# A change to a kernel

A Trainium2 kernel in Tile. Each change is traced through the code before it is run; then its result is given, and at the end why.

## The inputs

From the reference program:

~~~python
D_MODEL = 1024
BATCH = 1
SEQ = 1024
DEPTH = 1
CHUNK = 64
CONV_WIDTH = D_MODEL
CONV_GROUPS = 16
CONV_K = 3
LRU_WIDTH = D_MODEL
LRU_HEADS = 16
LRU_HEAD_DIM = LRU_WIDTH // LRU_HEADS
LRU_CONV_K = 4
LRU_C = 8.0
D_FF = ((-(-8 * D_MODEL // 3)) + 255) // 256 * 256
RMS_EPS = 1e-6
IN_WIDTHS = (CONV_WIDTH, CONV_WIDTH, CONV_WIDTH, LRU_WIDTH, LRU_WIDTH, D_MODEL, D_MODEL)
IN_TOTAL = sum(IN_WIDTHS)
SPLIT_POINTS = tuple(int(v) for v in np.cumsum(IN_WIDTHS)[:-1])
kernel_name = "hybrid_shortconv_rglru_gated_merge"
_drawn_inputs = setup_inputs
def setup_inputs(seed: int = 0) -> dict:
    key = jax.random.key(seed)
    ks = jax.random.split(key, 24)
    f32 = jnp.float32
    nrm = lambda k, shape, fan_in: jax.random.normal(k, shape, f32) * (fan_in ** -0.5)
    x = jax.random.normal(ks[0], (BATCH, SEQ, D_MODEL), f32)
    ln1_g = 1.0 + 0.02 * jax.random.normal(ks[1], (DEPTH, D_MODEL), f32)
    w_in = nrm(ks[2], (DEPTH, D_MODEL, IN_TOTAL), D_MODEL)
    conv_a_w = nrm(ks[3], (DEPTH, CONV_K, CONV_WIDTH), CONV_K)
    conv_b_w = nrm(ks[4], (DEPTH, LRU_CONV_K, LRU_WIDTH), LRU_CONV_K)
    conv_b_b = 0.02 * jax.random.normal(ks[5], (DEPTH, LRU_WIDTH), f32)
    lru_wa = nrm(ks[6], (DEPTH, LRU_HEADS, LRU_HEAD_DIM, LRU_HEAD_DIM), LRU_HEAD_DIM)
    lru_ba = 0.02 * jax.random.normal(ks[7], (DEPTH, LRU_WIDTH), f32)
    lru_wx = nrm(ks[8], (DEPTH, LRU_HEADS, LRU_HEAD_DIM, LRU_HEAD_DIM), LRU_HEAD_DIM)
    lru_bx = 0.02 * jax.random.normal(ks[9], (DEPTH, LRU_WIDTH), f32)
    u = jax.random.uniform(ks[10], (DEPTH, LRU_WIDTH), f32, 0.9, 0.999)
    s = u ** (1.0 / LRU_C)
    lru_lambda = jnp.log(s) - jnp.log1p(-s)
    w_out_a = nrm(ks[11], (DEPTH, CONV_WIDTH, D_MODEL), CONV_WIDTH)
    w_out_b = nrm(ks[12], (DEPTH, LRU_WIDTH, D_MODEL), LRU_WIDTH)
    gate_bias = 0.02 * jax.random.normal(ks[13], (DEPTH, 2, D_MODEL), f32)
    w_o = nrm(ks[14], (DEPTH, D_MODEL, D_MODEL), D_MODEL)
    ln2_g = 1.0 + 0.02 * jax.random.normal(ks[15], (DEPTH, D_MODEL), f32)
    w_ffn_gate = nrm(ks[16], (DEPTH, D_MODEL, D_FF), D_MODEL)
    w_ffn_up = nrm(ks[17], (DEPTH, D_MODEL, D_FF), D_MODEL)
    w_ffn_down = nrm(ks[18], (DEPTH, D_FF, D_MODEL), D_FF)
    final_g = 1.0 + 0.02 * jax.random.normal(ks[19], (D_MODEL,), f32)
    return {"x": x, "ln1_g": ln1_g, "w_in": w_in, "conv_a_w": conv_a_w,
            "conv_b_w": conv_b_w, "conv_b_b": conv_b_b, "lru_wa": lru_wa,
            "lru_ba": lru_ba, "lru_wx": lru_wx, "lru_bx": lru_bx,
            "lru_lambda": lru_lambda, "w_out_a": w_out_a, "w_out_b": w_out_b,
            "gate_bias": gate_bias, "w_o": w_o, "ln2_g": ln2_g,
            "w_ffn_gate": w_ffn_gate, "w_ffn_up": w_ffn_up,
            "w_ffn_down": w_ffn_down, "final_g": final_g}
def setup_inputs(seed=0):
    import zlib
    import numpy as np
    out = dict(_drawn_inputs(seed))
    spreads = {}
    factors = {'ln1_g': 2.743,
     'lru_ba': 59.662,
     'lru_bx': 54.703,
     'gate_bias': 8.0,
     'ln2_g': 12.072,
     'final_g': 8.047,
     'conv_b_b': 4.791}
    for name, (base, spread) in spreads.items():
        noise = np.random.default_rng([zlib.crc32(name.encode()), seed]).standard_normal(out[name].shape)
        drawn = base * np.exp(spread * noise) if base else spread * noise
        out[name] = __import__('jax').numpy.asarray(drawn.astype(out[name].dtype))
    for name, factor in factors.items():
        out[name] = (out[name] * factor).astype(out[name].dtype)
    return out
~~~

## The kernel

This version passes the check below.

~~~python
from collections import deque
from contextlib import ExitStack
import concourse.bass as bass
import concourse.tile as tile
from concourse import mybir
from concourse._compat import with_exitstack
from concourse.masks import make_identity
F32 = mybir.dt.float32
F32R = mybir.dt.float32r
AF = mybir.ActivationFunctionType
ALU = mybir.AluOpType
P = 128
T = 1024
D = 1024
KT = D // P
HN = 512
H0, H1 = slice(0, HN), slice(HN, T)
NFF = 22
EPS = 1e-6
NF, NW, NRAW, NSUM, NS, NT = 28, 6, 6, 3, 5, 10
LEAD = 5
PRIO = 400
GROUPS = ((0, 3), (3, 3), (6, 3))
LAST = 18
PIECES = ((0, 512), (512, 256), (768, 256))
V_CA, V_CB, V_CBB, V_BA, V_BX, V_LAM = 0, 24, 56, 64, 72, 80
V_GA, V_GB, V_G1, V_G2, V_GF = 88, 96, 104, 112, 120
NV = 128
PRODS = {
    "P1": ("A11", "B11", "a", True),
    "P5": ("S1", "T1", "c", True),
    "P6": ("S2", "T2", "b", False),
    "P2": ("A12", "B21", "a", False),
    "P7": ("S3", "T3", "b", False),
    "P4": ("A22", "T4", "b", False),
    "P3": ("S4", "B22", "c", False),
}
FORMS = ("B11", "T1", "T2", "B21", "T3", "T4", "B22")
@with_exitstack
def trunk(ctx: ExitStack, tc: tile.TileContext, xT, w_first, w_std, w_more, w_in, w_ob, w_oa, w_o, w_gu, wd0, wd1, wd2, w_dl,
          lru, vec, out):
    nc = tc.nc
    cp = ctx.enter_context(tc.tile_pool(name="cp", bufs=1))
    sb = ctx.enter_context(tc.tile_pool(name="sb", bufs=1))
    dr = ctx.enter_context(tc.tile_pool(name="dr", bufs=1, space=bass.MemoryType.DRAM))
    pp = ctx.enter_context(tc.tile_pool(name="pp", bufs=2, space=bass.MemoryType.PSUM))
    cnt = [0]
    def nm(s):
        cnt[0] += 1
        return f"{s}{cnt[0]}"
    def form(s):
        return sb.tile([P, 2, HN], F32R, tag="f", name=nm(s), bufs=NF)
    def wide(s, dt=F32):
        return sb.tile([P, T], dt, tag="f", name=nm(s), bufs=NF)
    def wtile(s):
        return sb.tile([P, 2, HN], F32R, tag="w", name=nm(s), bufs=NW)
    def raw_t(s):
        return sb.tile([P, HN], F32, tag="raw", name=nm(s), bufs=NRAW)
    def sum_t(s, dt=F32):
        return sb.tile([P, HN], dt, tag="sum", name=nm(s), bufs=NSUM)
    pool = {"s": tc.tile_pool(name="lp", bufs=1)}
    pool["now"] = pool["s"].__enter__()
    def second_pool():
        tick(1000)
        pool["s"].__exit__(None, None, None)
        pool["now"] = ctx.enter_context(tc.tile_pool(name="vp", bufs=1))
        pool["late"] = True
    def half(s, dt=F32):
        if "late" in pool:
            return sum_t(s, dt)
        return pool["now"].tile([P, HN], dt, tag="s", name=nm(s), bufs=NS)
    def late_t(s):
        return pool["now"].tile([P, T], F32, tag="v", name=nm(s), bufs=2)
    def tt(s):
        return sb.tile([P, T], F32, tag="t", name=nm(s), bufs=NT)
    def bank(tag):
        return pp.tile([P, HN], F32, tag=tag, name=nm("ps" + tag), bufs=2)
    sc = cp.tile([P, NV], F32, name="sc")
    nc.gpsimd.dma_start(sc, vec)
    ones_r = cp.tile([P, P], F32R, name="ones_r")
    nc.vector.memset(ones_r.bitcast(F32), 1.0)
    epst = cp.tile([P, 1], F32, name="epst")
    nc.vector.memset(epst, EPS)
    def col(base, c):
        return sc[:, base + c : base + c + 1]
    def split(src, hi, lo):
        nc.scalar.activation(hi, src, AF.Copy)
        nc.vector.tensor_sub(lo, src, hi.bitcast(F32))
    def split_w(src, s, n=HN):
        w = wtile(s)
        split(src, w[:, 0, :n], w[:, 1, :n])
        return w
    def mm(o, l, r, start, stop):
        nc.tensor.matmul(o, lhsT=l, rhs=r, start=start, stop=stop, skip_group_check=True)
    def sum_split(S, banks, tile_of):
        for h, b in zip((H0, H1), banks):
            hi, lo = tile_of("shi"), tile_of("slo")
            split(S[:, h], hi, lo)
            for i, s in enumerate((lo, hi)):
                mm(b, ones_r, s, i == 0, i == 1)
    def rstd(pst, R, v, y):
        n = pst.shape[-1]
        if n > 256:
            nc.scalar.activation(y, pst, AF.Ln, scale=1.0 / D, bias=epst[:, 0:1])
            nc.scalar.activation(y, y, AF.Exp, scale=-0.5)
        else:
            nc.scalar.activation(y, pst, AF.Sqrt, scale=1.0 / D, bias=epst[:, 0:1])
        nc.vector.tensor_scalar(v, pst, 1.0 / D, EPS, op0=ALU.mult, op1=ALU.add)
        if n <= 256:
            nc.vector.reciprocal(y, y)
        nc.vector.tensor_mul(v, v, y)
        nc.vector.scalar_tensor_tensor(v, v, -0.5, y, op0=ALU.mult, op1=ALU.mult)
        nc.vector.scalar_tensor_tensor(R, v, 1.5, y, op0=ALU.add, op1=ALU.mult)
    def form_steps(y, F, qs):
        def keep(n, q, src):
            f = form(n.lower())
            split(src, f[:, 0, :], f[:, 1, :])
            F[n][q] = f
        def b11(q):
            a, b = y[2 * q], y[2 * q + 1]
            keep("B11", q, a[:, H0])
            nc.vector.tensor_sub(a[:, H0], a[:, H0], a[:, H1])
        def b21(q):
            a, b = y[2 * q], y[2 * q + 1]
            keep("B21", q, b[:, H0])
            nc.vector.tensor_sub(b[:, H0], b[:, H0], a[:, H0])
        def t2(q):
            a, b = y[2 * q], y[2 * q + 1]
            nc.vector.tensor_add(a[:, H0], b[:, H1], a[:, H0])
            keep("T2", q, a[:, H0])
        def t1(q):
            keep("T1", q, y[2 * q][:, H0])
        def t3(q):
            a, b = y[2 * q], y[2 * q + 1]
            nc.vector.tensor_sub(a[:, H1], a[:, H1], b[:, H1])
            keep("T3", q, a[:, H1])
        def t4(q):
            keep("T4", q, y[2 * q + 1][:, H0])
        def b22(q):
            keep("B22", q, y[2 * q + 1][:, H1])
        return [[lambda q=q, f=f: f(q) for q in qs] for f in (b11, t1, t2, b21, t3, t4, b22)]
    seq = []
    class Pair:
        def __init__(self, w, F, nk, ev, c11=None):
            self.w, self.F, self.nk, self.ev, self.c11 = w, F, nk, ev, c11
            self.wf = {}
            self.raw = None
            self.classic = self.lone = False
            self.banks = {}
            self.before, self.after = {}, {}
    def add_stage(pairs, late=False):
        for i, p in enumerate(pairs):
            plist.append(p)
            full = [(p, x, 0, p.nk) for x in ("P1", "P5", "P6", "P2", "P7")]
            prev = add_stage.prev
            end = [] if prev is None else [(prev, x, 0, prev.nk) for x in ("P4", "P3")]
            if late and i < 2:
                p.classic, p.lone = True, i == 0
                part = [(p, x, 0, p.nk - 1) for x in ("P1", "P5", "P6")]
                if i == 0:
                    seq.extend(part[:2] + end[:1] + part[2:] + end[1:])
                else:
                    seq.extend(part)
                    for o in pairs[:2]:
                        seq.extend((o, x, o.nk - 1, o.nk) for x in ("P1", "P5", "P6"))
                    a, b = ([(o, x, 0, o.nk) for x in ("P2", "P7")] for o in pairs[:2])
                    seq.extend(a + b[:1] + end + b[1:])
            elif end:
                seq.extend(full[:2] + end[:1] + full[2:3] + end[1:] + full[3:])
            else:
                seq.extend(full)
            add_stage.prev = p
    add_stage.prev = None
    plist = []
    def end_stages():
        seq.extend((add_stage.prev, x, 0, add_stage.prev.nk) for x in ("P4", "P3"))
    def load_w(p):
        if p.raw is not None:
            return
        p.raw, p.sums = {}, {}
        order = ("A11", "A21", "A22", "A12") if p.lone else ("A11", "A22", "A21", "A12")
        for n in order:
            i = ("A11", "A12", "A21", "A22").index(n)
            p.raw[n] = raw_t("raw")
            nc.sync.dma_start(p.raw[n][:, : p.nk * P], p.w[:, i].rearrange("p k m -> p (k m)"))
    def left_form(p, x):
        n = PRODS[x][0]
        if n in p.wf:
            return
        c = p.nk * P
        load_w(p)
        if n == "A11" and p is not plist[-1]:
            load_w(plist[plist.index(p) + 1])
        r, s = p.raw, p.sums
        def add(t, a, b, n=n):
            nc.vector.tensor_add(t[:, :c], a[:, :c], b[:, :c])
            s[n] = t
        if n == "S1":
            add(sum_t("s"), r["A21"], r["A22"])
        if n == "S2":
            add(s["S1"], s["S1"], r["A11"])
        if n == "S4":
            add(s["S2"], s["S2"], r["A12"])
        if n == ("S2" if p.lone else "S3"):
            add(sum_t("s"), r["A11"], r["A21"], "S3")
        p.wf[n] = split_w((s[n] if n in s else r[n])[:, :c], "w" + n.lower(), c)
    bg = deque()
    def tick(n=1):
        for _ in range(n):
            if bg:
                bg.popleft()()
    def product(p, x, k0, k1):
        wn, bn, tag, opens = PRODS[x]
        if tag not in p.banks:
            p.banks[tag] = bank(tag)
        b, w = p.banks[tag], p.wf[wn]
        for k in range(k0, k1):
            f = p.F[bn][k]
            for n, (i, j) in enumerate(((1, 0), (0, 1), (0, 0))):
                mm(b, w[:, i, k * P : (k + 1) * P], f[:, j, :],
                   (opens or p.classic and x == "P6") and k == 0 and n == 0, k == p.nk - 1 and n == 2)
    def read_banks(p, x):
        b = p.banks
        if x == "P1":
            p.t = tt("ca"), tt("cb")
            if p.classic:
                nc.scalar.activation(p.t[1][:, H0], b["a"], AF.Copy)
            else:
                b["b"] = bank("b")
                nc.scalar.activation(b["b"], b["a"], AF.Copy, scale=-1.0)
        t0, t1 = p.t
        if x == "P5" and not p.classic:
            nc.scalar.activation(t1[:, H1], b["c"], AF.Copy)
        if x == "P6":
            if p.classic:
                nc.vector.tensor_sub(t0[:, H1], b["b"], t1[:, H0])
            else:
                nc.scalar.activation(t0[:, H1], b["b"], AF.Copy)
        if x == "P2":
            if p.c11:
                p.c11(0, t0[:, H0], b["a"])
            else:
                nc.scalar.activation(t0[:, H0], b["a"], AF.Copy)
        if x == "P7":
            if p.classic:
                nc.vector.tensor_sub(t1[:, H1], b["b"], t1[:, H0])
                nc.vector.tensor_sub(t1[:, H1], t1[:, H1], b["c"])
            else:
                nc.vector.tensor_sub(t1[:, H1], b["b"], t1[:, H1])
        if x == "P4":
            if p.classic:
                nc.vector.tensor_sub(t1[:, H0], b["b"], t1[:, H0])
            elif p.c11:
                p.c11(1, t1[:, H0], b["b"])
            else:
                nc.scalar.activation(t1[:, H0], b["b"], AF.Copy)
        if x == "P3":
            nc.vector.tensor_sub(t0[:, H1], b["c"], t0[:, H1])
    def evacuate(p, x):
        with tc.high_priority(offset=PRIO):
            read_banks(p, x)
        if x == "P3":
            p.ev(*p.t)
    def new_forms(nk=4):
        return {n: [None] * nk for n in FORMS}
    def at_last(pair, y, F, qs):
        early = 2 if len(qs) < len(F["B11"]) else 4
        for i, group in enumerate(form_steps(y, F, qs)):
            x = ("P5", "P5", "P2" if early == 2 else "P6", "P2", "P7", "P4", "P3")[i]
            if i < 2:
                group, rest = group[:early], group[early:]
                pair.after.setdefault("P2", []).extend(rest)
            pair.after.setdefault(x, []).extend(group)
    dsa = [dr.tile([P, T], F32, name=f"dsa{c}") for c in range(KT)]
    dsb = [dr.tile([P, T], F32, name=f"dsb{c}") for c in range(KT)]
    dya = [dr.tile([P, T], F32, name=f"dya{c}") for c in range(KT)]
    dyb = [dr.tile([P, T], F32, name=f"dyb{c}") for c in range(KT)]
    dmb = [dr.tile([P, T], F32, name=f"dmb{c}") for c in range(KT)]
    dx2 = [dr.tile([P, T], F32, name=f"dx2{c}") for c in range(KT)]
    dmi = [dr.tile([P, T], F32, name=f"dmi{c}") for c in range(NFF)]
    lam = sc[:, V_LAM : V_LAM + 8]
    sp = cp.tile([P, 8], F32, name="sp")
    e1 = cp.tile([P, 8], F32, name="e1")
    e2 = cp.tile([P, 8], F32, name="e2")
    e3 = cp.tile([P, 8], F32, name="e3")
    cpos = cp.tile([P, 8], F32, name="cpos")
    cneg = cp.tile([P, 8], F32, name="cneg")
    def softplus():
        nc.scalar.activation(e1, lam, AF.Abs)
        nc.scalar.activation(e1, e1, AF.Exp, scale=-1.0)
        nc.gpsimd.tensor_scalar(e2, e1, 2.0, None, op0=ALU.add)
        nc.vector.reciprocal(e2, e2)
        nc.gpsimd.tensor_mul(e1, e1, e2)
        nc.gpsimd.tensor_mul(e2, e1, e1)
        nc.gpsimd.tensor_scalar(e3, e2, 2.0 / 17, 2.0 / 15, op0=ALU.mult, op1=ALU.add)
        for d in (13, 11, 9, 7, 5, 3, 1):
            nc.gpsimd.tensor_mul(e3, e3, e2)
            nc.gpsimd.tensor_scalar(e3, e3, 2.0 / d, None, op0=ALU.add)
        nc.gpsimd.tensor_mul(e3, e3, e1)
        nc.gpsimd.tensor_scalar(sp, lam, -1.0, 0.0, op0=ALU.mult, op1=ALU.max)
        nc.gpsimd.tensor_add(sp, sp, e3)
        nc.gpsimd.tensor_scalar(cpos, sp, 8.0, None, op0=ALU.mult)
        nc.gpsimd.tensor_scalar(cneg, sp, -8.0, None, op0=ALU.mult)
    def conv_taps(u, src, base, nk, which=None):
        for k in which or range(nk - 1):
            sh = nk - 1 - k
            nc.vector.scalar_tensor_tensor(
                u[:, sh:], src[:, : T - sh], base(k), u[:, sh:], op0=ALU.mult, op1=ALU.add
            )
    hs = [None] * KT
    def lru_steps(c, xb):
        st = {}
        def conv():
            u = tt("u")
            st["u"] = u
            nc.scalar.activation(u, xb, AF.Identity, scale=col(V_CB + 24, c), bias=col(V_CBB, c))
            conv_taps(u, xb, lambda k: col(V_CB + 8 * k, c), 4, (0,))
        def conv2():
            conv_taps(st["u"], xb, lambda k: col(V_CB + 8 * k, c), 4, (1, 2))
        def weights():
            r = raw_t("lraw")
            nc.sync.dma_start(r[:, : 2 * P], lru[c].rearrange("p g m -> p (g m)"))
            w = pool["now"].tile([P, 2, 2 * P], F32R, tag="lw", name=nm("lw"), bufs=1)
            split(r[:, : 2 * P], w[:, 0], w[:, 1])
            st["w"] = w[:, 0], w[:, 1]
        def gates(h):
            u = st["u"]
            if h is H0:
                weights()
            hi, lo = st["uh"] = half("uh", F32R), half("ul", F32R)
            split(u[:, h], hi, lo)
        def gates2(h):
            (hi, lo), (whi, wlo) = st["uh"], st["w"]
            bs = bank("x"), bank("x")
            for g, b in enumerate(bs):
                gs = slice(g * P, (g + 1) * P)
                for n, (l, r) in enumerate(((wlo, hi), (whi, lo), (whi, hi))):
                    mm(b, l[:, gs], r, n == 0, n == 2)
            r, i = half("r"), half("i")
            nc.scalar.activation(r, bs[0], AF.Sigmoid, bias=col(V_BA, c))
            nc.scalar.activation(i, bs[1], AF.Sigmoid, bias=col(V_BX, c))
            st["r"], st["i"] = r, i
        def decay(h):
            r = st["r"]
            a, w = half("aa"), half("w")
            nc.scalar.activation(a, r, AF.Exp, scale=cneg[:, c : c + 1])
            nc.scalar.activation(r, r, AF.Tanh, scale=cpos[:, c : c + 1])
            nc.scalar.activation(w, a, AF.Square)
            nc.gpsimd.tensor_mul(st["i"], st["i"], st["u"][:, h])
            nc.vector.scalar_tensor_tensor(w, w, 1.0, r, op0=ALU.add, op1=ALU.mult)
            nc.scalar.activation(w, w, AF.Sqrt)
            st["a"], st["b"] = a, w
        def scan(h):
            u, a, w = st["u"], st["a"], st["b"]
            nc.vector.tensor_mul(w, w, st["i"])
            init = 0.0 if h is H0 else u[:, HN - 1 : HN]
            nc.vector.tensor_tensor_scan(u[:, h], a, w, init, op0=ALU.mult, op1=ALU.add)
            if h is H1:
                hs[c] = u
        return [conv, conv2, lambda: gates(H0), lambda: gates2(H0), lambda: decay(H0), lambda: scan(H0),
                lambda: gates(H1), lambda: gates2(H1), lambda: decay(H1), lambda: scan(H1)]
    def ev_xb(q):
        def f(t0, t1):
            for c, t in ((2 * q, t0), (2 * q + 1, t1)):
                bg.extend(lru_steps(c, t))
        return f
    def ev_g(q):
        def f(t0, t1):
            for t in (t0, t1):
                nc.scalar.activation(t[:, H1], t[:, H1], AF.Gelu_apprx_tanh)
            def step(c, t):
                nc.vector.tensor_mul(t, t, hs[c])
                nc.gpsimd.dma_start(dyb[c], t)
            bg.extend(lambda c=c, t=t: step(c, t) for c, t in ((2 * q, t0), (2 * q + 1, t1)))
        return f
    def gate_done(c, t, base, dst):
        nc.scalar.activation(t, t, AF.Sigmoid, bias=col(base, c))
        nc.gpsimd.dma_start(dst[c], t)
    def ev_gate(q, base, dst):
        def f(t0, t1):
            for i, t in enumerate((t0, t1)):
                nc.scalar.activation(t[:, H1], t[:, H1], AF.Sigmoid, bias=col(base, 2 * q + i))
                nc.gpsimd.dma_start(dst[2 * q + i], t)
        return f
    def c11_act(func, base=None, q=0):
        def f(i, dst, src):
            if base is None:
                nc.scalar.activation(dst, src, func)
            else:
                nc.scalar.activation(dst, src, func, bias=col(base, 2 * q + i))
        return f
    cx = {}
    def ev_c(q):
        def f(t0, t1):
            cx[q] = t0, t1
        return f
    def ev_x(q):
        def f(t0, t1):
            def step(i, t):
                c, s = 2 * q + i, cx[q][i]
                nc.vector.tensor_mul(s, s, t)
                nc.scalar.activation(t, s, AF.Copy, scale=col(V_CA + 16, c))
            def step2(i, t):
                conv_taps(t, cx[q][i], lambda k: col(V_CA + 8 * k, 2 * q + i), 3)
                if i == 1:
                    cx[q] = t0, t1
            for i, t in enumerate((t0, t1)):
                bg.append(lambda i=i, t=t: step(i, t))
                bg.append(lambda i=i, t=t: step2(i, t))
        return f
    def ev_b(q):
        def f(t0, t1):
            def step(i, t):
                nc.vector.tensor_mul(t, t, cx[q][i])
                nc.gpsimd.dma_start(dya[2 * q + i], t)
            bg.extend(lambda i=i, t=t: step(i, t) for i, t in enumerate((t0, t1)))
        return f
    xs, wfs, h1 = [], [], []
    std = [[bank(t), bank(t)] for t in "abc"]
    sums = [bank("x"), bank("x")]
    for _ in range(10):
        nc.tensor.matmul(sums[0][:, :P], lhsT=ones_r, rhs=ones_r, start=True, stop=True)
    raws = []
    def load_first(k):
        x = tt("x")
        src = xT[k * P : (k + 1) * P, :]
        r = raw_t("raw")
        if k == 0:
            nc.sync.dma_start(x[:, H0], src[:, H0])
            nc.scalar.dma_start(r[:, : 3 * P], w_first[k])
            nc.sync.dma_start(x[:, H1], src[:, H1])
        else:
            nc.sync.dma_start(r[:, : 3 * P], w_first[k])
            nc.sync.dma_start(x, src)
        xs.append(x)
        raws.append(r)
    def std_mm(k, w, cols, banks):
        hi, lo = h1[k]
        for h, b in zip((H0, H1), banks):
            for n, (l, r) in enumerate(((1, hi), (0, lo), (0, hi))):
                r2 = r if n != 1 else lo
                mm(b, w[:, l, cols], (hi, lo, hi)[n][:, h], k == 0 and n == 0, k == KT - 1 and n == 2)
    LAG = 2
    S = wide("S")
    def small(s, dt=F32):
        return pool["now"].tile([P, HN], dt, tag="s", name=nm(s), bufs=NS)
    def first_mm(k):
        for n in range(3):
            std_mm(k, wfs[k], slice(n * P, (n + 1) * P), std[n])
    load_first(0)
    load_first(1)
    for k in range(KT):
        if k + 2 < KT:
            load_first(k + 2)
        x = xs[k]
        wfs.append(split_w(raws[k][:, : 3 * P], "wf", 3 * P))
        hi, lo = wide("h", F32R), wide("h", F32R)
        for hh in ((H0, H1) if k == 0 else (slice(0, T),)):
            nc.scalar.activation(hi[:, hh], x[:, hh], AF.Copy, scale=col(V_G1, k))
            nc.vector.scalar_tensor_tensor(
                lo[:, hh], x[:, hh], col(V_G1, k), hi[:, hh].bitcast(F32), op0=ALU.mult, op1=ALU.subtract
            )
        h1.append((hi, lo))
        if k == 0:
            nc.scalar.activation(S, x, AF.Square)
        else:
            for hh in (H0, H1):
                sq = small("sq")
                nc.scalar.activation(sq, x[:, hh], AF.Square)
                nc.vector.tensor_add(S[:, hh], S[:, hh], sq)
        if k == KT - 1:
            R = tt("R")
            sum_split(S, sums, lambda s: small(s, F32R))
            for h, b in zip((H0, H1), sums):
                rstd(b, R[:, h], small("v"), small("y"))
        if k >= LAG:
            first_mm(k - LAG)
    for k in range(KT - LAG, KT):
        first_mm(k)
    def std_out(c, banks):
        for h, b in zip((H0, H1), banks):
            g = small("sg")
            nc.vector.tensor_mul(g, b, R[:, h])
            nc.scalar.activation(g, g, AF.Sigmoid, bias=col(V_GA, c))
            nc.gpsimd.dma_start(dsa[c][:, h], g)
    def std_w(src, n=HN):
        r = raw_t("raw")
        nc.sync.dma_start(r[:, :n], src)
        return split_w(r[:, :n], "ws", n)
    w4 = [std_w(w_std[:, 4 * i : 4 * i + 4].rearrange("p k m -> p (k m)")) for i in range(2)]
    for c in (1, 2):
        std_out(c, std[c])
    last = [bank("b"), bank("b")]
    for k in range(KT):
        std_mm(k, w4[k // 4], slice((k % 4) * P, (k % 4 + 1) * P), last)
    more = [[bank(t), bank(t)] for t in "cx"]
    w5 = [std_w(w_more[i]) for i in range(4)]
    for k in range(KT):
        for n in range(2):
            std_mm(k, w5[k // 2], slice((2 * (k % 2) + n) * P, (2 * (k % 2) + n + 1) * P), more[n])
    F1 = new_forms()
    for k in range(KT):
        nc.vector.scalar_tensor_tensor(xs[k], xs[k], col(V_G1, k), R, op0=ALU.mult, op1=ALU.mult)
    std_out(3, last)
    std_out(0, std[0])
    steps = form_steps(xs, F1, range(4))
    softplus()
    pairs = []
    n_in = [0]
    def proj(ev, c11=None):
        pairs.append(Pair(w_in[n_in[0]], F1, 4, ev, c11))
        n_in[0] += 1
    for q in range(4):
        proj(ev_xb(q))
        proj(ev_c(q))
        proj(ev_x(q))
        proj(ev_b(q))
        proj(ev_g(q), c11_act(AF.Gelu_apprx_tanh))
    for q in range(3, 4):
        proj(ev_gate(q, V_GA, dsa), c11_act(AF.Sigmoid, V_GA, q))
    for q in range(4):
        proj(ev_gate(q, V_GB, dsb), c11_act(AF.Sigmoid, V_GB, q))
    add_stage(pairs)
    first_pair = pairs[0]
    def loads_before(pair, x, src, n0, n1, into):
        def f():
            for c in range(n0, n1):
                t = tt("y")
                nc.gpsimd.dma_start(t, src[c])
                into[c - n0] = t
        pair.before.setdefault(x, []).append(f)
    F2, y2 = new_forms(), [None] * KT
    pairs[-3].before.setdefault("P1", []).append(second_pool)
    loads_before(pairs[-2], "P7", dyb, 0, KT, y2)
    pairs[-1].before.setdefault("P1", []).append(lambda: at_last(pairs[-1], y2, F2, range(4)))
    def loaded(src, c0):
        ts = late_t("ld"), late_t("ld")
        for i, t in enumerate(ts):
            nc.gpsimd.dma_start(t, src[c0 + i])
        return ts
    def ev_ob(q):
        def f(t0, t1):
            for i, (t, s) in enumerate(zip((t0, t1), loaded(dsb, 2 * q))):
                nc.vector.tensor_mul(t, t, s)
                nc.gpsimd.dma_start(dmb[2 * q + i], t)
        return f
    pb = [Pair(w_ob[q], F2, 4, ev_ob(q)) for q in range(4)]
    add_stage(pb)
    F3, y3 = new_forms(), [None] * KT
    loads_before(pb[-2], "P7", dya, 0, KT, y3)
    pb[-1].before.setdefault("P1", []).append(lambda: at_last(pb[-1], y3, F3, range(4)))
    mg = [None] * KT
    F4 = new_forms()
    def ev_oa(q):
        def f(t0, t1):
            s = loaded(dsa, 2 * q)
            for i, t in enumerate((t0, t1)):
                nc.vector.tensor_mul(t, t, s[i])
            s = loaded(dmb, 2 * q)
            for i, t in enumerate((t0, t1)):
                nc.vector.tensor_add(t, t, s[i])
                mg[2 * q + i] = t
            if q == 3:
                for group in form_steps(mg, F4, (3,)):
                    for g in group:
                        g()
        return f
    pa_ = [Pair(w_oa[q], F3, 4, ev_oa(q)) for q in range(4)]
    add_stage(pa_)
    pa_[-1].before.setdefault("P1", []).append(lambda: at_last(pa_[-1], mg, F4, range(3)))
    F5, h2, S2 = new_forms(), [None] * KT, {}
    def ev_o(q):
        def f(t0, t1):
            xs_ = loaded([xT[m * P : (m + 1) * P, :] for m in range(KT)], 2 * q)
            for i, (t, x) in enumerate(zip((t0, t1), xs_)):
                m = 2 * q + i
                nc.vector.tensor_add(x, x, t)
                nc.scalar.activation(t, x, AF.Copy, scale=col(V_G2, m))
                h2[m] = t
                nc.gpsimd.dma_start(dx2[m], x)
                if m == 0:
                    S2[0] = pool["now"].tile([P, T], F32, name="S2")
                for h in (H0, H1):
                    if m == 0:
                        nc.scalar.activation(S2[0][:, h], x[:, h], AF.Square)
                    else:
                        sq = sum_t("sq")
                        nc.scalar.activation(sq, x[:, h], AF.Square)
                        nc.vector.tensor_add(S2[0][:, h], S2[0][:, h], sq)
            if q == 3:
                for group in form_steps(h2, F5, (3,)):
                    for g in group:
                        g()
        return f
    po = [Pair(w_o[q], F4, 4, ev_o(q)) for q in range(4)]
    add_stage(po, late=True)
    po[-1].before.setdefault("P1", []).append(lambda: at_last(po[-1], h2, F5, range(3)))
    gs = {}
    def norm2():
        S, st = S2[0], {}
        def parts():
            st["hi"], st["lo"] = (pool["now"].tile([P, T], F32R, tag="v", name=nm(s), bufs=2) for s in ("nh", "nl"))
            split(S, st["hi"], st["lo"])
        def sums():
            st["b"] = bank("x"), bank("x")
            for h, b in zip((H0, H1), st["b"]):
                for i, s in enumerate((st["lo"], st["hi"])):
                    mm(b, ones_r, s[:, h], i == 0, i == 1)
        def root():
            st["y"] = y = late_t("ny")
            for h, b in zip((H0, H1), st["b"]):
                nc.scalar.activation(y[:, h], b, AF.Ln, scale=1.0 / D, bias=epst[:, 0:1])
        def root2():
            st["v"] = v = late_t("nv")
            nc.scalar.activation(st["y"], st["y"], AF.Exp, scale=-0.5)
            for h, b in zip((H0, H1), st["b"]):
                nc.vector.tensor_scalar(v[:, h], b, 1.0 / D, EPS, op0=ALU.mult, op1=ALU.add)
        def newton():
            v, y = st["v"], st["y"]
            nc.vector.tensor_mul(v, v, y)
            nc.vector.scalar_tensor_tensor(v, v, -0.5, y, op0=ALU.mult, op1=ALU.mult)
        def newton2():
            nc.vector.scalar_tensor_tensor(S, st["v"], 1.5, st["y"], op0=ALU.add, op1=ALU.mult)
        bg.extend((parts, sums, root, root2, newton, newton2))
    def ev_fg(i):
        def f(t0, t1):
            gs[i] = t0, t1
            def silu(t):
                for h in (H0, H1):
                    nc.vector.tensor_mul(t[:, h], t[:, h], S2[0][:, h])
                nc.scalar.activation(t, t, AF.Silu)
            def scale(t):
                nc.vector.tensor_mul(t, t, S2[0])
            bg.extend(lambda g=g, t=t: g(t) for g in (silu, scale) for t in (t0, t1))
        return f
    def ev_fu(i):
        def f(t0, t1):
            def step(n, t):
                nc.vector.tensor_mul(t, t, gs[i][n])
                nc.gpsimd.dma_start(dmi[2 * i + n], t)
            bg.extend(lambda n=n, t=t: step(n, t) for n, t in enumerate((t0, t1)))
        return f
    pf = []
    for i in range(NFF // 2):
        pf.append(Pair(w_gu[2 * i], F5, 4, ev_fg(i)))
        pf.append(Pair(w_gu[2 * i + 1], F5, 4, ev_fu(i)))
    add_stage(pf, late=True)
    pf[1].after.setdefault("P6", []).append(norm2)
    x2 = [None] * KT
    NL = NFF - LAST
    ml, mids, wl = [None] * NL, [None] * NL, [None] * KT
    prev = pf
    pds = []
    for gi, ((q0, n), w) in enumerate(zip(GROUPS, (wd0, wd1, wd2))):
        F, y = new_forms(n), [None] * (2 * n)
        def ev_d(q, gi=gi):
            def f(t0, t1):
                for i, (t, s) in enumerate(zip((t0, t1), loaded(dx2, 2 * q))):
                    m = 2 * q + i
                    nc.vector.tensor_add(t, t, s)
                    if gi < len(GROUPS) - 1:
                        nc.gpsimd.dma_start(dx2[m], t)
                    else:
                        x2[m] = t
            return f
        loads_before(prev[-2], "P7", dmi, 2 * q0, 2 * (q0 + n), y)
        if gi == len(GROUPS) - 1:
            loads_before(prev[-1], "P6", dmi, LAST, NFF, ml)
        prev[-1].before.setdefault("P1", []).append(
            lambda p=prev[-1], y=y, F=F, n=n: at_last(p, y, F, range(n)))
        pds.append([Pair(w[q], F, n, ev_d(q)) for q in range(4)])
        add_stage(pds[-1])
        prev = pds[-1]
    end_stages()
    def mid_split(j):
        hi, lo = wide("mh", F32R), wide("ml", F32R)
        split(ml[j], hi, lo)
        mids[j] = hi, lo
    def wl_split(m):
        r = raw_t("raw")
        nc.sync.dma_start(r, w_dl[m])
        wl[m] = form("wl")
        split(r, wl[m][:, 0], wl[m][:, 1])
    for j in range(NL):
        pds[-1][0].after.setdefault(("P7", "P4", "P3", "P3")[j], []).append(lambda j=j: mid_split(j))
    for m in range(KT):
        x = ("P1", "P5", "P5", "P6", "P6", "P2", "P2", "P7")[m]
        pds[-1][-1].after.setdefault(x, []).append(lambda m=m: wl_split(m))
    ones_f = ones_r.bitcast(F32)
    parts = {}
    class Piece:
        def __init__(self, o, n):
            self.o, self.n = o, n
            self.xs, self.sq, self.steps = [], [], []
        def product(self, m, tag):
            o, n = self.o, self.n
            p = bank(tag)[:, :n]
            for i in range(NL):
                hi, lo = mids[i]
                for z, (l, r) in enumerate(((1, hi), (0, lo), (0, hi))):
                    mm(p, wl[m][:, l, i * P : (i + 1) * P], r[:, o : o + n], i == 0 and z == 0, i == NL - 1 and z == 2)
            x = x2[m][:, o : o + n]
            nc.vector.tensor_add(x, x, p)
            self.xs.append(x)
            q = wide("sq")[:, :n]
            nc.scalar.activation(q, x, AF.Square)
            self.sq.append(q)
            if 2 < m < 6 if o + n == T else m > 1:
                nc.vector.tensor_add(self.sq[0], self.sq[0], self.sq.pop(1))
        def norm(self):
            n = self.n
            q = bank("x")
            if n > 256:
                q = q[:, :n]
                for i, s in enumerate(self.sq):
                    mm(q, ones_f, s, i == 0, i == len(self.sq) - 1)
                y, v, t = (wide("r")[:, :n] for _ in range(3))
                rstd(q, y, v, t)
            else:
                with tc.high_priority(offset=PRIO):
                    y = self.by_tokens(q)
            self.steps = [lambda m=m: self.step(m, y) for m in range(KT)]
        def by_tokens(self, q):
            n = self.n
            nb = n // P
            for b in range(nb):
                for i, s in enumerate(self.sq):
                    mm(q[:, b : b + 1], s[:, b * P : (b + 1) * P], ones_f[:, :1], i == 0, i == len(self.sq) - 1)
            r, v, t = (cp.tile([P, nb], F32, name=nm("r")) for _ in range(3))
            rstd(q[:, :nb], r, v, t)
            dg = wide("dg")[:, :n]
            for b in range(nb):
                nc.vector.tensor_scalar(dg[:, b * P : (b + 1) * P], ident, r[:, b : b + 1], None, op0=ALU.mult)
            R = bank("a" if self is parts[-1] else "x")[:, :n]
            mm(R, ones_f, dg, True, True)
            return R
        def step(self, m, R):
            o, n = self.o, self.n
            if m % 2 == 0:
                self.tile = wide("o")
            i = m % 2
            dst = self.tile[:, i * n : (i + 1) * n]
            nc.vector.scalar_tensor_tensor(dst, self.xs[m], col(V_GF, m), R, op0=ALU.mult, op1=ALU.mult)
            if i:
                dma = nc.sync if m % 4 == 1 else nc.scalar
                dma.dma_start(
                    out[(m - 1) * P : (m + 1) * P, o : o + n].rearrange("(i p) t -> p i t", p=P),
                    self.tile[:, : 2 * n].rearrange("p (i t) -> p i t", i=2),
                )
    parts = [Piece(*a) for a in PIECES]
    def ahead(ms):
        def f():
            for m in ms:
                parts[0].product(m, "ax"[m % 2])
        return f
    pds[-1][-1].after.setdefault("P7", []).append(ahead((0, 1)))
    pds[-1][-1].after.setdefault("P4", []).append(ahead((2, 3)))
    for group in steps[:2]:
        for g in group:
            g()
    for x, group in zip(("P1", "P5", "P6", "P2", "P7"), steps[2:]):
        first_pair.after.setdefault(x, []).extend(group)
    first_pair.after["P1"].insert(0, lambda: std_out(4, more[0]))
    first_pair.after["P1"].insert(1, lambda: std_out(5, more[1]))
    order = [(p, x) for p, x, k0, k1 in seq]
    wi = [0]
    def feed(upto):
        while wi[0] < min(upto, len(order)):
            left_form(*order[wi[0]])
            wi[0] += 1
    feed(LEAD + 1)
    for i, (p, x, k0, k1) in enumerate(seq):
        if k0 == 0:
            for f in p.before.pop(x, ()):
                f()
        product(p, x, k0, k1)
        if k1 == p.nk:
            evacuate(p, x)
        feed(i + 2 + LEAD)
        if k1 == p.nk:
            for f in p.after.pop(x, ()):
                f()
        tick(1)
    ident = wide("ident")[:, :P]
    make_identity(nc, ident)
    for i, p in enumerate(parts):
        for m in range(len(p.xs), KT):
            p.product(m, "bca"[m % 3])
            if i and m == 2:
                parts[i - 1].norm()
            for d in parts[:i]:
                if d.steps:
                    d.steps.pop(0)()
    for p in parts:
        if p is parts[-1]:
            p.norm()
        for f in p.steps:
            f()
def kernel(x, ln1_g, w_in, conv_a_w, conv_b_w, conv_b_b, lru_wa, lru_ba, lru_wx, lru_bx, lru_lambda,
           w_out_a, w_out_b, gate_bias, w_o, ln2_g, w_ffn_gate, w_ffn_up, w_ffn_down, final_g):
    import numpy as np
    import concourse.bacc as bacc
    from concourse.bass_utils import run_bass_kernel_spmd
    def cols(a):
        a = np.asarray(a)
        return a.reshape(-1, KT, P).transpose(2, 0, 1).reshape(P, -1)
    def chunks(w):
        w = np.asarray(w)
        k, n = w.shape
        return w.reshape(k // P, P, n // P, P).transpose(2, 1, 0, 3)
    def paired(w, tiles, k0=0, nk=None):
        w = w[np.asarray(tiles)]
        nk = w.shape[2] // 2 if nk is None else nk
        w = w[:, :, 2 * k0 : 2 * (k0 + nk)]
        w = w.reshape(-1, 2, P, nk, 2, P).transpose(0, 2, 1, 4, 3, 5)
        return np.ascontiguousarray(w).reshape(-1, P, 4, nk, P)
    vec = np.concatenate(
        [cols(a) for a in (conv_a_w[0], conv_b_w[0], conv_b_b[0], lru_ba[0], lru_bx[0], lru_lambda[0],
                           gate_bias[0], ln1_g[0], ln2_g[0], final_g)], axis=1)
    wi = chunks(w_in[0])
    C_B, C_C, C_X, C_XB, C_G, C_GA, C_GB = range(0, 56, 8)
    first = np.ascontiguousarray(wi[C_GA : C_GA + 3].transpose(2, 1, 0, 3)).reshape(KT, P, 3 * P)
    tiles = []
    for q in range(4):
        for c in (C_XB, C_C, C_X, C_B, C_G):
            tiles += [c + 2 * q, c + 2 * q + 1]
    tiles += list(range(C_GA + 6, C_GA + 8)) + list(range(C_GB, C_GB + 8))
    wg, wu, wd = chunks(w_ffn_gate[0]), chunks(w_ffn_up[0]), chunks(w_ffn_down[0])
    pg, pu = paired(wg, range(NFF)), paired(wu, range(NFF))
    wdl = wd[:, :, LAST:]
    wa, wx = np.asarray(lru_wa)[0], np.asarray(lru_wx)[0]
    lru = np.zeros((KT, P, 2, P), wa.dtype)
    for c in range(KT):
        for g, w in enumerate((wa, wx)):
            lru[c, :64, g, :64] = w[2 * c]
            lru[c, 64:, g, 64:] = w[2 * c + 1]
    arrays = {
        "xT": np.ascontiguousarray(np.asarray(x)[0].T),
        "w_first": first,
        "w_std": np.ascontiguousarray(wi[C_GA + 3]),
        "w_more": np.ascontiguousarray(wi[C_GA + 4 : C_GA + 6].reshape(2, P, 4, 2, P).transpose(2, 1, 3, 0, 4)).reshape(4, P, 4 * P),
        "w_in": paired(wi, tiles),
        "w_ob": paired(chunks(w_out_b[0]), range(KT)),
        "w_oa": paired(chunks(w_out_a[0]), range(KT)),
        "w_o": paired(chunks(w_o[0]), range(KT)),
        "w_gu": np.ascontiguousarray(np.stack([pg, pu], axis=1)).reshape(NFF, P, 4, 4, P),
        "wd0": paired(wd, range(KT), *GROUPS[0]),
        "wd1": paired(wd, range(KT), *GROUPS[1]),
        "wd2": paired(wd, range(KT), *GROUPS[2]),
        "w_dl": np.ascontiguousarray(wdl).reshape(KT, P, -1),
        "lru": lru,
        "vec": np.ascontiguousarray(vec),
    }
    nc = bacc.Bacc("TRN2", target_bir_lowering=False, num_devices=1)
    args = [nc.dram_tensor(f"in_{n}", a.shape, mybir.dt.from_np(a.dtype), kind="ExternalInput").ap()
            for n, a in arrays.items()]
    o = nc.dram_tensor("out_0", (D, T), F32, kind="ExternalOutput").ap()
    with tile.TileContext(nc) as tc:
        trunk(tc, *args, o)
    r = run_bass_kernel_spmd(nc, [{f"in_{n}": a for n, a in arrays.items()}], core_ids=[0])
    return np.ascontiguousarray(r.results[0]["out_0"].T)[None]
~~~

## The check

Each version is built for the chip and then run in the instruction-level simulator with its race detector on. The run must end, and the outputs must be finite and agree with the reference within bounds. A version can fail by a data race, a semaphore race, a deadlock, NaN or inf, wrong values, a read of memory that it has not written, or a refusal by the build. The simulator fills memory that was never written with NaN and refuses most reads of bytes that still belong to an earlier tile. Tile gives a tile its slot at its first write; tiles of one tag take their slots in the order in which the code first writes them, while other ready work may be reordered; a deadlock over slots is found when the kernel is built.

## Change 1, to the kernel above

~~~diff
--- before.py
+++ after.py
@@ -35,6 +35,7 @@
     "P4": ("A22", "T4", "b", False),
     "P3": ("S4", "B22", "c", False),
 }
+LAST_READ = {"P2": (0, 0), "P7": (1, 1), "P4": (1, 0), "P3": (0, 1)}
 FORMS = ("B11", "T1", "T2", "B21", "T3", "T4", "B22")
 @with_exitstack
 def trunk(ctx: ExitStack, tc: tile.TileContext, xT, w_first, w_std, w_more, w_in, w_ob, w_oa, w_o, w_gu, wd0, wd1, wd2, w_dl,
@@ -138,7 +139,26 @@
             keep("T4", q, y[2 * q + 1][:, H0])
         def b22(q):
             keep("B22", q, y[2 * q + 1][:, H1])
+        if qs is None:
+            return keep
         return [[lambda q=q, f=f: f(q) for q in qs] for f in (b11, t1, t2, b21, t3, t4, b22)]
+    def last_row(y, F, q, i, h):
+        keep = form_steps(y, F, None)
+        a, b = y[2 * q], y[2 * q + 1]
+        if (i, h) == (0, H0):
+            keep("B11", q, a[:, H0])
+        if (i, h) == (1, H0):
+            keep("B21", q, b[:, H0])
+        if (i, h) == (0, H1):
+            nc.vector.tensor_sub(a[:, H0], a[:, H0], a[:, H1])
+            keep("T1", q, a[:, H0])
+            nc.vector.tensor_add(a[:, H0], b[:, H1], a[:, H0])
+            keep("T2", q, a[:, H0])
+            nc.vector.tensor_sub(a[:, H1], a[:, H1], b[:, H1])
+            keep("T3", q, a[:, H1])
+            nc.vector.tensor_sub(b[:, H0], b[:, H0], a[:, H0])
+            keep("T4", q, b[:, H0])
+            keep("B22", q, b[:, H1])
     seq = []
     class Pair:
         def __init__(self, w, F, nk, ev, c11=None):
@@ -148,6 +168,7 @@
             self.classic = self.lone = False
             self.banks = {}
             self.before, self.after = {}, {}
+            self.block = None
     def add_stage(pairs, late=False):
         for i, p in enumerate(pairs):
             plist.append(p)
@@ -156,15 +177,16 @@
             end = [] if prev is None else [(prev, x, 0, prev.nk) for x in ("P4", "P3")]
             if late and i < 2:
                 p.classic, p.lone = True, i == 0
-                part = [(p, x, 0, p.nk - 1) for x in ("P1", "P5", "P6")]
+                part = [(p, x, 0, p.nk - (x != "P1")) for x in ("P1", "P5", "P6")]
                 if i == 0:
                     seq.extend(part[:2] + end[:1] + part[2:] + end[1:])
                 else:
                     seq.extend(part)
+                    a, b = ([(o, x, 0, o.nk) for x in ("P2", "P7")] for o in pairs[:2])
+                    seq.extend(a[:1])
                     for o in pairs[:2]:
-                        seq.extend((o, x, o.nk - 1, o.nk) for x in ("P1", "P5", "P6"))
-                    a, b = ([(o, x, 0, o.nk) for x in ("P2", "P7")] for o in pairs[:2])
-                    seq.extend(a + b[:1] + end + b[1:])
+                        seq.extend((o, x, o.nk - 1, o.nk) for x in ("P5", "P6"))
+                    seq.extend(a[1:] + b[:1] + end + b[1:])
             elif end:
                 seq.extend(full[:2] + end[:1] + full[2:3] + end[1:] + full[3:])
             else:
@@ -259,7 +281,10 @@
     def evacuate(p, x):
         with tc.high_priority(offset=PRIO):
             read_banks(p, x)
-        if x == "P3":
+            if p.block and x in LAST_READ:
+                i, h = LAST_READ[x]
+                p.block(i, (H0, H1)[h], p.t[i])
+        if x == "P3" and not p.block:
             p.ev(*p.t)
     def new_forms(nk=4):
         return {n: [None] * nk for n in FORMS}
@@ -560,12 +585,30 @@
             for i, t in enumerate((t0, t1)):
                 nc.vector.tensor_add(t, t, s[i])
                 mg[2 * q + i] = t
-            if q == 3:
-                for group in form_steps(mg, F4, (3,)):
-                    for g in group:
-                        g()
-        return f
+        return f
+    def by_blocks(pair, load, use):
+        order = [(0, H0), (1, H1), (1, H0), (0, H1)]
+        got = {}
+        def more(n):
+            if n < len(order):
+                v = got[n] = late_t("lb")
+                load(*order[n], v)
+        def block(i, h, t):
+            n = order.index((i, h))
+            use(i, h, t, got[n])
+            more(n + 2)
+        pair.block = block
+        pair.before.setdefault("P5", []).append(lambda: (more(0), more(1)))
+    def oa_load(i, h, v):
+        nc.gpsimd.dma_start(v[:, H0], dsa[6 + i][:, h])
+        nc.gpsimd.dma_start(v[:, H1], dmb[6 + i][:, h])
+    def oa_use(i, h, t, v):
+        mg[6 + i] = t
+        nc.vector.tensor_mul(t[:, h], t[:, h], v[:, H0])
+        nc.vector.tensor_add(t[:, h], t[:, h], v[:, H1])
+        last_row(mg, F4, 3, i, h)
     pa_ = [Pair(w_oa[q], F3, 4, ev_oa(q)) for q in range(4)]
+    by_blocks(pa_[3], oa_load, oa_use)
     add_stage(pa_)
     pa_[-1].before.setdefault("P1", []).append(lambda: at_last(pa_[-1], mg, F4, range(3)))
     F5, h2, S2 = new_forms(), [None] * KT, {}
@@ -587,12 +630,23 @@
                         sq = sum_t("sq")
                         nc.scalar.activation(sq, x[:, h], AF.Square)
                         nc.vector.tensor_add(S2[0][:, h], S2[0][:, h], sq)
-            if q == 3:
-                for group in form_steps(h2, F5, (3,)):
-                    for g in group:
-                        g()
         return f
     po = [Pair(w_o[q], F4, 4, ev_o(q)) for q in range(4)]
+    def o_load(i, h, v):
+        nc.gpsimd.dma_start(v[:, H0], xT[(6 + i) * P : (7 + i) * P, h])
+    def o_use(i, h, t, v):
+        m, x = 6 + i, v[:, H0]
+        h2[m] = t
+        nc.vector.tensor_add(x, x, t[:, h])
+        nc.scalar.activation(t[:, h], x, AF.Copy, scale=col(V_G2, m))
+        last_row(h2, F5, 3, i, h)
+        nc.gpsimd.dma_start(dx2[m][:, h], x)
+        def square():
+            sq = v[:, H1]
+            nc.scalar.activation(sq, x, AF.Square)
+            nc.vector.tensor_add(S2[0][:, h], S2[0][:, h], sq)
+        bg.append(square)
+    by_blocks(po[3], o_load, o_use)
     add_stage(po, late=True)
     po[-1].before.setdefault("P1", []).append(lambda: at_last(po[-1], h2, F5, range(3)))
     gs = {}
~~~

### Trace

1. The hunks in order:
 - `LAST_READ` maps P2, P7, P4, P3 to (tile, half).
 - `form_steps` returns `keep` when `qs is None`. `last_row` builds the seven forms of one row (tag "f").
 - `Pair.block` is new and starts as None.
 - `add_stage(late=True)`: P1 runs whole, and P2 of pair 0 moves ahead of the P5/P6 tails (banks a, b, c; tags "w", "t").
 - `evacuate` calls `p.block` inside the high-priority region, and skips `p.ev` for block pairs.
 - `ev_oa` and `ev_o` lose their `q == 3` forms.
 - `by_blocks`, `oa_load`/`oa_use` and `o_load`/`o_use` are new. They use `late_t` (tag "v", bufs=2), Pool DMAs, `dsa`, `dmb`, `xT`, `dx2`, `S2[0]`, and `bg` for the squares.

2. Form arithmetic. Does `last_row` compute T4 from the wrong `a[:, H0]`? The list in `form_steps` runs `(b11, t1, t2, b21, ...)`, so b21 subtracts an `a[:, H0]` that already holds T2. `last_row` keeps B21 at (1, H0). At (0, H1) it forms T1, T2 and T3, then `tensor_sub(b[:, H0], b[:, H0], a[:, H0])` with T2 in `a[:, H0]`. T1 uses `a[:, H1]` before T3 overwrites it. The values are the same.

3. Block finality. Are the halves final when `block` runs? Pairs 3 of `pa_` and `po` are not classic. P2 writes `t0[:, H0]`, P7 `t1[:, H1]`, P4 `t1[:, H0]` and P3 `t0[:, H1]`, each for the last time. `mg[6]` is set at P2 and `mg[7]` at P7, so both names exist by P4, where `last_row` reads b. At P2 `y[2*q+1]` is still None, but it is only bound, not used.

4. New `seq`. Pair 0: P1 k=0..3, P5 k=0..2, previous P4, P6 k=0..2, previous P3. Pair 1: P1 whole, P5 and P6 partial. Then P2_0, the P5/P6 tails of both pairs, P7_0, P2_1, P4_0, P3_0, P7_1.
 - P1 needs B11[3], kept at P2 of the previous stage's last pair. P2_0 needs B21[3], kept at previous P4. The tails need T1[3] and T2[3], kept at previous P3. All are earlier in code.
 - P1's early evacuation copies bank a into `t1[:, H0]` before P2 adds to it; Tile tracks that read and write.

5. Tag "t", NT = 10. `tt` for `po[0]` now comes at its P1: eight `mg` tiles plus two make 10. Pair 1's two come after the T3 group (P7) has freed tiles 0, 2, 4. It fits.

6. Tag "f", NF = 28. New forms against slots freed by the old stage: 4 against 8 after P5, 5 at P2's block, 13 against 16 after P2, 16 against 20 after P7, 17 at P4's block, 20 against 24 after P4, 25 at P3's block, and 28 against 28 after P3. It fits.

7. Tag "w", NW = 6. By P2_0 both A11 forms are done, leaving S1_0, S2_0, S1_1, S2_1, A12_0 and S3_0: six. A12_1 follows the tails' releases. No cycle appears there.

8. Tag "v" at `pa_[3]`. `pair.before.setdefault("P5", ...)` runs `more(0), more(1)` and takes both slots. For pair 3 the order is P1, P5, previous P4, P6, previous P3, P2, P7. `ev_oa(2)` therefore runs after P5 and asks for four more "v" tiles. Does that close a ring?
 - lb0 is released by `oa_use` at P2, lb1 at P7. These touch `mg[6]`, `mg[7]`, lb0, lb1 and form B11[3]. B11[3] is written in code before B11[2], which waits on `mg[4]`.
 - P2 and P7 of `pa_[3]` read F3, not F4. The two `dsa` tiles follow P2 and P7, then `dmb`, then lb2 and lb3 for P4 and P3.
 - `po[0]`'s P1, which needs B11[2], stands after P7 on the PE. The stage is slowed, with no cycle.

9. Tag "v" at `po[3]`, same positions. lb0 and lb1 are first written before `po[3]`'s P5 by `nc.gpsimd.dma_start(v[:, H0], xT[...])`. Next, `ev_o(2)` at previous P3 calls `loaded(...)`, whose two tiles, ld4 and ld5, are third and fourth in the tag. With bufs=2 they need lb0 and lb1 released.
 What releases lb0? Its accessors are the load, `tensor_add(x, x, t[:, h])`, the scaled copy, the `dx2` store, and in `square()` both `nc.scalar.activation(sq, x, AF.Square)` and `nc.vector.tensor_add(S2[0][:, h], S2[0][:, h], sq)`, where `sq = v[:, H1]` lies in lb0 itself.

10. Can that last add run before ld4 arrives? Block 0 is (0, H0), so it updates `S2[0][:, H0]` in place. `square` is appended to `bg` at `po[3]`'s P2, after `ev_o(2)` was written. `ev_o(2)` already holds `tensor_add(S2[0][:, h], S2[0][:, h], sq)` for m = 4 and 5, and H0 is among its halves. Both are read-modify-writes of the same bytes, so the later one in code depends on the earlier.
 The earlier one takes `sq` from `x[:, h]`, the ld4 tile. The ring is:
 - ld4's first write waits for a slot, lb0 or lb1;
 - lb0's release waits for its S2 add;
 - that add waits for m = 4's S2 add over H0;
 - that add waits for ld4.

11. Could lb1 free a slot for ld4 instead? lb1 is block (1, H1). Its square adds into `S2[0][:, H1]` after `ev_o(2)`'s H1 adds for m = 4 and m = 5, the first of which reads ld4. It is held the same way.
 Could ld4 be written ahead of lb0? Tiles of one tag are first written in code order, and lb0 and lb1 come before `po[2]`'s P3. Does the high-priority region help? It only reorders ready work. `pool["now"]` at this point is "vp", and every "v" tile uses bufs=2. The ring stands. Stage `pa_` escaped it because `oa_use` keeps no shared accumulator.

12. Remaining places. `dx2[m][:, h]` is stored by halves, both before `ev_d` reads them. `norm2` is queued in `bg` after the squares. `o_use` operands are SBUF on ScalarE and VectorE, and Pool only issues DMAs. None of these fails earlier.

13. Weighing. The ring of steps 9 to 11 follows from code order and two slots, so it holds on every schedule and is met while the kernel is built, before any value exists. The forecast is a deadlock over the "v" slots at `po[3]`.

Verdict before the run: it deadlocks (chance of passing: 4 in 100).

### Result

The version deadlocked.

~~~text
DeadlockException: Deadlock detected!
Tile ld1099_6725 (needed by I-6727, InstDMACopy from kernel.py::564) is waiting for a slot of tag 'v' of pool 'vp' (bufs=2); all of that tag's slots are held by lb1084_6635, lb1085_6637.
Tile raw1089_6657 (needed by I-6658, InstDMACopy from kernel.py::207) is waiting for a slot of tag 'raw' of pool 'sb' (bufs=6); all of that tag's slots are held by raw1061_6496, raw1062_6498, raw1063_6500, raw1064_6502, raw1087_6653, raw1088_6655.
If the tiles on a line above must be live at the same time, raise bufs= for their tag or give some of them another tag.
  line 912, in kernel: with tile.TileContext(nc) as tc:
~~~

## Trying a fix

Steps 9 to 11 found this: ld1099 is ld4, and lb1084 and lb1085 hold both slots of tag 'v' in pool 'vp' (bufs=2). The raw1089 line is likely a consequence, through `sum` tiles queued behind `sq`. The repair must write lb0 and lb1 after ld4 and ld5.

~~~diff
--- before.py
+++ after.py
@@ -599,5 +599,5 @@
             more(n + 2)
         pair.block = block
-        pair.before.setdefault("P5", []).append(lambda: (more(0), more(1)))
+        pair.before.setdefault("P2", []).append(lambda: (more(0), more(1)))
     def oa_load(i, h, v):
         nc.gpsimd.dma_start(v[:, H0], dsa[6 + i][:, h])
~~~

The previous pair's P3 comes before P2 in `seq`, so ld4 and ld5 take their slots first and the S2 chain and the slot order run the same way; `pa_[3]` gets the same safe order. The remaining risk is lb2, written in code before lb0's `square()`, but that square needs no later tile. The changed late sequence before the FFN pairs could still hide a second slot fault; the slot counts suggest none. Chance of passing: 85 in 100.

The patched version passed the check.

The run confirms the forecast: the patch cures the ring, and no second slot fault showed; the patched version was not run on a chip. "The repair must write lb0 and lb1 after ld4 and ld5" is too strong: a tag of their own for the lb tiles would also break the ring, if the pool had room for it. The same line also moves the first two block loads of `pa_[3]`, which had no ring, to a later place in the code. The link to the 'raw' line stays likely.

## Why change 1 failed

The deciding rule is the task's: tiles of one tag are first written in code order, and a slot comes free only after the last use of the tile in it, here with bufs=2. Before the change `ev_o(3)` took its tiles through `loaded` after `ev_o(2)`, so the order of the slots and the order of the adds into `S2[0]` were the same.

On a chip. The build stops while the instructions are being ordered, so no program exists and nothing reaches a chip.

The trace in hindsight. The forecast was right. Step 10 decided it, and step 11 closes lb1 the same way. One sentence is false without consequence: step 7 says that A12_1 follows the tails' releases, but `feed` writes A12_1 right after the product P2_0, ahead of the tails in code, and it can take the slot that A12_0 leaves when P2_0 ends. Recounted, the form totals of step 6 (4, 5, 13, 16, 17, 20, 25, 28) and the order in step 4 hold. The message settles the tag and the holders of its slots; the name count fits `po[3]` rather than `pa_[3]`, as step 8 argued. The 'raw' line was not foreseen.

To carry over. When a change claims tiles of a small tag earlier, list every later claim of that tag that comes before their release, and check whether the release waits on that claim, including through an in-place accumulator updated in code order.
